# A change to a kernel

A Trainium2 kernel in raw Bass. Each change is traced through the code before it is run; then its result is given, and at the end why.

## The inputs

From the reference program:

~~~python
D_MODEL = 1024
BATCH = 1
SEQ = 256
DEPTH = 1
DEC_BATCH = 8
DEC_SEQ = 1
PAST_LEN = 2048
PAGE_SIZE = 128
A_WIDTH = D_MODEL // 2
A_HEADS = 8
A_HEAD_DIM = A_WIDTH // A_HEADS
B_WIDTH = D_MODEL - A_WIDTH
B_GROUPS = 8
MIX_WIDTH = A_WIDTH + B_WIDTH
IN_WIDTH = 2 * A_WIDTH + 3 * B_WIDTH
CHUNK = 128
CONV_W = 3
N_MEM = 256
X_HEADS = 4
X_HEAD_DIM = D_MODEL // X_HEADS
N_EXPERTS = 32
TOP_K = 4
D_EXPERT = D_MODEL
SWIGLU_LIMIT = 7.0
SWIGLU_ALPHA = 1.702
MOE_BLOCK = 128
EPS = 1e-5
kernel_name = "hybrid_spatialgate_shortconv_memxattn_moe_step"
_drawn_inputs = setup_inputs
def setup_inputs(seed: int = 0) -> dict:
    key = jax.random.key(seed)
    ks = jax.random.split(key, 32)
    f32 = jnp.float32
    nrm = lambda k, shape, s: jax.random.normal(k, shape, f32) * s
    gain = lambda k, shape: 1.0 + 0.05 * jax.random.normal(k, shape, f32)
    return {
        "x_prompt": nrm(ks[0], (BATCH, SEQ, D_MODEL), 1.0),
        "x_sample": nrm(ks[1], (DEC_BATCH, DEC_SEQ, D_MODEL), 1.0),
        "mem_prompt": nrm(ks[2], (BATCH, N_MEM, D_MODEL), 1.0),
        "cache_mem_k": nrm(ks[3], (DEPTH, DEC_BATCH, N_MEM, X_HEADS, X_HEAD_DIM), 1.0),
        "cache_mem_v": nrm(ks[4], (DEPTH, DEC_BATCH, N_MEM, X_HEADS, X_HEAD_DIM), 1.0),
        "state_conv": nrm(ks[5], (DEPTH, DEC_BATCH, CONV_W - 1, B_WIDTH), 1.0),
        "g_mix": gain(ks[6], (DEPTH, D_MODEL)),
        "w_in": nrm(ks[7], (DEPTH, D_MODEL, IN_WIDTH), D_MODEL ** -0.5),
        "g_v": gain(ks[8], (DEPTH, A_HEADS, A_HEAD_DIM)),
        "w_spatial": nrm(ks[9], (DEPTH, A_HEADS, CHUNK, CHUNK), CHUNK ** -0.5),
        "b_spatial": gain(ks[10], (DEPTH, A_HEADS, CHUNK)),
        "w_conv": nrm(ks[11], (DEPTH, CONV_W, B_WIDTH), CONV_W ** -0.5),
        "w_out": nrm(ks[12], (DEPTH, MIX_WIDTH, D_MODEL), MIX_WIDTH ** -0.5),
        "g_xattn": gain(ks[13], (DEPTH, D_MODEL)),
        "g_mem": gain(ks[14], (DEPTH, D_MODEL)),
        "w_q": nrm(ks[15], (DEPTH, D_MODEL, D_MODEL), D_MODEL ** -0.5),
        "w_k": nrm(ks[16], (DEPTH, D_MODEL, D_MODEL), D_MODEL ** -0.5),
        "w_v": nrm(ks[17], (DEPTH, D_MODEL, D_MODEL), D_MODEL ** -0.5),
        "w_xo": nrm(ks[18], (DEPTH, D_MODEL, D_MODEL), D_MODEL ** -0.5),
        "g_moe": gain(ks[19], (DEPTH, D_MODEL)),
        "w_router": nrm(ks[20], (DEPTH, D_MODEL, N_EXPERTS), D_MODEL ** -0.5),
        "b_router": nrm(ks[21], (DEPTH, N_EXPERTS), 0.01),
        "w_gate_up": nrm(ks[22], (DEPTH, N_EXPERTS, D_MODEL, 2 * D_EXPERT), D_MODEL ** -0.5),
        "b_gate_up": nrm(ks[23], (DEPTH, N_EXPERTS, 2 * D_EXPERT), 0.02),
        "w_down": nrm(ks[24], (DEPTH, N_EXPERTS, D_EXPERT, D_MODEL), D_EXPERT ** -0.5),
        "b_down": nrm(ks[25], (DEPTH, N_EXPERTS, D_MODEL), 0.02),
        "g_final": gain(ks[26], (D_MODEL,)),
    }
def setup_inputs(seed=0):
    import zlib
    import numpy as np
    out = dict(_drawn_inputs(seed))
    spreads = {}
    factors = {'g_xattn': 4.064, 'b_gate_up': 6.075, 'b_down': 7.036, 'b_router': 3.082}
    for name, (base, spread) in spreads.items():
        noise = np.random.default_rng([zlib.crc32(name.encode()), seed]).standard_normal(out[name].shape)
        drawn = base * np.exp(spread * noise) if base else spread * noise
        out[name] = __import__('jax').numpy.asarray(drawn.astype(out[name].dtype))
    for name, factor in factors.items():
        out[name] = (out[name] * factor).astype(out[name].dtype)
    return out
~~~

## The kernel

This version passes the check below. Parts that the changes do not touch are left out, as marked.

~~~python
from contextlib import ExitStack
import numpy as np
import concourse.bass as bass
from concourse import mybir
from concourse.alu_op_type import AluOpType as ALU
ACT = mybir.ActivationFunctionType
F32 = mybir.dt.float32
I32 = mybir.dt.int32
AX = mybir.AxisListType
P = 128
D = 1024
KT = D // P
NP_ = 256
NS = 8
T = NP_ + NS
TT = 3
NMEM = 256
HEADS = 4
NE = 32
TOPK = 4
SLOTS = 64
RING = 12
SLOT = 2048
EPS = 1e-5
LIMIT = 7.0
ALPHA = 1.702
PARAM_WIDTH = [("g_mix", 8), ("g_xattn", 8), ("g_mem", 8), ("g_moe", 8), ("g_final", 8), ("g_v", 4),
               ("w_conv", 12), ("w00", 4), ("state", 64), ("b_sp", 512), ("router", 256), ("b_router", 32),
               ("b_gu", 512)]
PARAM_AT = {}
# ... lines 31 to 34 left out
NPARAM = _at
NGAIN = PARAM_AT["g_v"][0]
IN_CHUNKS = [2, 3, 0, 1, 4, 5, 8, 9, 6, 7]
FRONT_CHUNKS = ([("w_k", c) for c in range(4)] + [("w_v", c) for c in range(4)]
# ... lines 39 to 41 left out
NF = len(FRONT_CHUNKS)
CHUNK_AT = {key: n for n, key in enumerate(FRONT_CHUNKS)}
GROUPS = ([("k", 0), ("k", 1), "mem_ssq"] + [("k", m) for m in range(2, 8)]
# ... lines 45 to 47 left out
          + [("sg", m) for m in range(4)] + [("in", m) for m in range(12, 16)]
          + [("out", m) for m in range(8)] + [("q", 0), "ssq1"] + [("q", m) for m in range(1, 8)]
          + [("s", t, h) for t in range(2) for h in range(2)] + ["sS"] + [("pT", h) for h in range(4)]
          + ["pST"] + [("o", m) for m in range(8)] + ["oS", "oST"] + [("xo", m) for m in range(8)]
          + ["lg", "ssq2", "lgT"] + [("htok", n) for n in range(6)] + ["rank", "gT"] + [("ga", n) for n in range(4)])
G = {name: n for n, name in enumerate(GROUPS)}
NG = len(GROUPS)
CONSTS = 11
def build(nc, x_t, mem_t, w_k, w_v, w_in, w_out, w_q, w_xo, kc, vc, w_gu, w_dn, params, ws_t,
# ... lines 57 to 59 left out
    with ExitStack() as ctx:
        def sb(name, shape, dt=F32):
            return ctx.enter_context(nc.sbuf_tensor(name, shape, dt))
        def sem(name):
            return ctx.enter_context(nc.semaphore(name))
        ring = sb("ring", [P, RING, SLOT])
        resid = sb("resid", [P, KT, T])
        par = sb("par", [P, NPARAM])
        ones = sb("ones", [P, P])
        ident = sb("ident", [P, P])
        before = sb("before", [P, P])
# ... lines 71 to 75 left out
        sixty4 = sb("sixty4", [P, 4])
        valid = sb("valid", [P, TT])
        eps = sb("eps", [P, 1])
        ssum = sb("ssum", [P, 3 * P])
        rstd_tok = sb("rstd_tok", [P, TT])
        rstd = sb("rstd", [P, 2, T])
        rank = sb("rank", [P, TT, NE])
        gate = sb("gate", [P, TT, NE])
        iters = sb("iters", [1, 1], I32)
        arena = sb("arena", [P, 20700])
        def view(at, *shape):
            n = int(np.prod(shape))
            v = arena[:, at:at + n]
            if len(shape) == 2:
                v = v.rearrange("p (a b) -> p a b", a=shape[0])
            elif len(shape) == 3:
                v = v.rearrange("p (a b c) -> p a b c", a=shape[0], b=shape[1])
            elif len(shape) == 4:
                v = v.rearrange("p (a b c d) -> p a b c d", a=shape[0], b=shape[1], c=shape[2])
            return v
# ... lines 96 to 102 left out
        probs = view(at, 2, 4, NMEM)
# ... lines 104 to 123 left out
        p_flat = view(sq_at, NS * 2 * HEADS * 32)
        s_s = view(at, NMEM)
        s_st = view(at + 256, 2, P)
# ... lines 127 to 133 left out
        lg = small[:, 384:480].rearrange("p (a b) -> p a b", a=TT)
        gt4 = small[:, 480:608].rearrange("p (a b) -> p a b", a=TT + 1)
        gt = gt4[:, 0:TT, :]
        eq = small[:, 608:704].rearrange("p (a b) -> p a b", a=TT)
        cum = small[:, 704:800].rearrange("p (a b) -> p a b", a=TT)
        ex = small[:, 800:896].rearrange("p (a b) -> p a b", a=TT)
        top8 = small[:, 896:920].rearrange("p (a b) -> p a b", a=TT)
        cnt3 = small[:, 920:923]
        gsum = small[:, 923:926]
# ... lines 143 to 145 left out
        att_m = small[:, 932:942]
        att_s = small[:, 942:952]
# ... lines 148 to 159 left out
        tb = view(2 * D, KT, 2 * SLOTS)
        sig = view(3 * D, KT, SLOTS)
# ... lines 162 to 167 left out
        ps = ctx.enter_context(nc.psum_tensor("ps", [P, 8, 512], F32))
        def bank(name):
            return ps[:, G[name] % 8, :]
        def par_of(name):
            a, b = PARAM_AT[name]
            return par[:, a:b]
# ... lines 174 to 180 left out
            sem(n) for n in ("x_in", "gains_in", "par_in", "ws_in", "bdn_in"))
        mem_in = [sem(f"mem_in{n}") for n in range(2)]
        landed = [sem(f"landed{n}") for n in range(RING)]
        kv_stored = sem("kv_stored")
        mix_stored = sem("mix_stored")
        y_stored = sem("y_stored")
        grp = sem("grp")
        emptied = sem("emptied")
        kc_used = sem("kc_used")
        vc_used = sem("vc_used")
        const_ready = sem("const_ready")
        pool_step = sem("pool_step")
        dve_step = sem("dve_step")
# ... lines 194 to 210 left out
        qd_ready = sem("qd_ready")
        pd_zero = sem("pd_zero")
        pd_ready = sem("pd_ready")
        s_exp = sem("s_exp")
        p_ready = sem("p_ready")
        os_ready = sem("os_ready")
        lt_zero = sem("lt_zero")
        ex_in = sem("ex_in")
        ex_out = sem("ex_out")
        sel_ready = sem("sel_ready")
# ... lines 221 to 226 left out
        p_built = sem("p_built")
# ... lines 228 to 233 left out
        t_read = sem("t_read")
        g_ready = sem("g_ready")
        u_ready = sem("u_ready")
        ug_ready = sem("ug_ready")
        sig_ready = sem("sig_ready")
# ... lines 239 to 241 left out
        side_filled = sem("side_filled")
        side_copied = sem("side_copied")
# ... lines 244 to 248 left out
        def front_free(eng, n):
            kind, c = FRONT_CHUNKS[n]
            if kind == "kc" and c < NS - 1:
                eng.wait_ge(kc_used, c + 1)
            elif kind == "vc" and c < NS - 1:
                eng.wait_ge(vc_used, c + 1)
            else:
                last = {"w_k": ("k", 2 * c + 1), "w_v": ("v", c, 1), "w_in": ("in", 2 * c + 1),
                        "w_out": ("out", 2 * c + 1), "w_q": ("q", 2 * c + 1), "w_xo": ("xo", 2 * c + 1),
                        "kc": "sS", "vc": "oS"}[kind]
                eng.wait_ge(grp, G[last] + 1)
        def front_uses(slot):
            return len(range(slot, NF, RING))
        def slot_of(c):
            return (NF + c) % RING
        def columns(t, first):
            quads = t[:].rearrange("p a (q c) -> p a q c", c=4)
            return quads[:, :, bass.ds(first, 1), :].rearrange("p a q c -> p a (q c)")
        def hot(t):
            return t[:].rearrange("p a (e s) -> p a e s", e=4)
        @block.sync
        def _(sp):
            for half in range(2):
                sp.dma_start(mem_raw[:, 4 * half:4 * half + 4, :], mem_t[:, 4 * half:4 * half + 4, :]).then_inc(mem_in[half], 16)
            for n, (kind, c) in enumerate(FRONT_CHUNKS):
                if n == 2:
                    sp.dma_start(resid[:], x_t).then_inc(x_in, 16)
                if n >= RING:
                    front_free(sp, n - RING)
                sp.dma_start(ring[:, n % RING, :], front_dram[kind][c]).then_inc(landed[n % RING], 16)
            def expert_chunk(e, c):
                dst = ring[:, slot_of(c), :]
                if c < 8:
                    src = w_gu[bass.ds(e, 1), c].rearrange("a p n -> (a p) n")
                else:
                    dst = dst.rearrange("p (k n) -> p k n", k=2)
                    src = w_dn[bass.ds(e, 1), 2 * (c - 8):2 * (c - 8) + 2].rearrange("a k p n -> p (a k) n")
                sp.dma_start(dst, src).then_inc(landed[slot_of(c)], 16)
            for c in range(RING):
                front_free(sp, NF - RING + c)
                expert_chunk(0, c)
            def expert_loads(e, expert):
                for c in range(RING):
                    if c == 7:
                        sp.wait_ge(gu_done, e)
                    elif c == 11:
                        sp.wait_ge(d_done, e)
                    else:
                        sp.wait_ge(w_used, e * 10 - 9 + (c if c < 7 else c - 1))
                    expert_chunk(expert, c)
            with sp.Fori(1, NE) as e:
                expert_loads(e, e)
            sp.wait_ge(iters_ready, 1)
            end = sp.value_load(iters[0:1, 0:1], min_val=4, max_val=20)
            with sp.If(end > 4):
                with sp.Fori(1, end >> 2) as again:
                    with sp.Fori(0, NE) as expert:
                        expert_loads(again * NE + expert, expert)
            for m in range(0, KT, 2):
                sp.wait_ge(y_done, m + 2)
                sp.dma_start(y_t[:, m:m + 2, :], resid[:, m:m + 2, :]).then_inc(y_stored, 16)
            sp.wait_ge(y_stored, 16 * KT // 2)
            sp.wait_ge(kv_stored, 32)
            sp.wait_ge(mix_stored, 48)
# ... lines 313 to 316 left out
            def step(ins, s=pool_step):
                counts[s.name] = counts.get(s.name, 0) + 1
                ins.then_inc(s, 1)
                pool.wait_ge(s, counts[s.name])
# ... lines 321 to 360 left out
            def build_w(first, number):
                nc.gpsimd.tensor_tensor(hot(w_hot), hot(p_hot), columns(gate, first).unsqueeze(3).to_broadcast([P, TT, 4, SLOTS]),
                                        ALU.mult).then_inc(w_built, 1)
                pool.wait_ge(w_built, number)
                nc.gpsimd.tensor_tensor(columns(rank, first), columns(rank, first),
                                        sixty4[:].unsqueeze(1).to_broadcast([P, TT, 4]), ALU.subtract).then_inc(rank_cut, 1)
                pool.wait_ge(rank_cut, number)
# ... lines 368 to 384 left out
        def _(act):
# ... lines 386 to 388 left out
            def emptied_by(name):
                act.wait_ge(emptied, G[name] + 1)
            def root(name, v, mean_of=D):
                act.wait_ge(grp, G[name] + 1)
                ins = nc.scalar.activation(v, bank(name)[:, 0:v.shape[-1]], ACT.Sqrt, bias=eps[:], scale=1.0 / mean_of)
                ins.then_inc(std_ready, 1)
# ... lines 395 to 429 left out
                emptied_by(("out", m))
                nc.scalar.activation(sq[:, m, :], resid[:, m, :], ACT.Square).then_inc(sq_ready, 1)
            root("ssq1", rstd[:, 0, :])
            for n in range(4):
                emptied_by(("s", n // 2, n % 2))
                v = probs[:, n // 2, 2 * (n % 2):2 * (n % 2) + 2, :]
                nc.scalar.activation(v, v, ACT.Exp, scale=1.0 / 16.0).then_inc(s_exp, 1)
            emptied_by("sS")
            nc.scalar.activation(s_s[:], s_s[:], ACT.Exp, scale=1.0 / 16.0).then_inc(s_exp, 1)
            act.wait_ge(grp, G["oS"] + 1)
            for m in range(KT):
                emptied_by(("xo", m))
                nc.scalar.activation(sq[:, m, :], resid[:, m, :], ACT.Square).then_inc(sq_ready, 1)
            root("ssq2", rstd_tok[:])
            act.wait_ge(late_zero, 1)
            act.wait_ge(rstd_ready, 4)
            for n in range(6):
                rows = P if n < 4 else NS
                act.wait_ge(grp, G[("htok", n)] + 1)
                nc.scalar.activation(h_tok[0:rows, n // 2, 512 * (n % 2):512 * (n % 2) + 512], bank(("htok", n))[0:rows],
                                     ACT.Copy, scale=rstd_tok[0:rows, n // 2:n // 2 + 1]).then_inc(tok_copied, 1)
            act.wait_ge(ex_in, 1)
            nc.scalar.activation(ex[:], ex[:], ACT.Exp).then_inc(ex_out, 1)
            act.wait_ge(late_zero, 5)
            act.dma_start(bdn[0:NE, :], b_down).then_inc(bdn_in, 16)
            act.wait_ge(iters_ready, 1)
            end = act.value_load(iters[0:1, 0:1], min_val=4, max_val=20)
            act.wait_ge(emptied, NG)
            with act.Fori(0, end) as it:
                for j in range(8):
# ... lines 460 to 465 left out
                    if i % 2 == 0:
                        act.wait_ge(side_filled, pos + 2)
                        nc.scalar.activation(g_hot[:, i // 2, :], ps[:, 5, 0:T], ACT.Copy).then_inc(side_copied, 1)
                        pos = pos + 1
                    act.wait_ge(side_filled, pos + 2)
                    nc.scalar.activation(xg[:, nxt, 2 * i:2 * i + 2, :], ps[:, 5, :].rearrange("p (a b) -> p a b", a=2),
                                         ACT.Copy).then_inc(side_copied, 1)
                    act.wait_ge(g_ready, e + 1)
                    nc.scalar.activation(sig[:], tb[:, :, 0:SLOTS], ACT.Sigmoid, scale=ALPHA).then_inc(sig_ready, 1)
                    act.wait_ge(d_done, e + 1)
                    row = SLOTS * (i % 2)
                    nc.scalar.activation(y_hot[row:row + 64, i // 2, 0:512], ps[0:64, 4, :], ACT.Copy)
# ... lines 478 to 485 left out
        def _(dve):
            for credit in (t_read, c_added):
                dve.sem_inc(credit, 1)
            TTN, TS, STT = nc.vector.tensor_tensor, nc.vector.tensor_scalar, nc.vector.scalar_tensor_tensor
            copy = nc.vector.tensor_copy
            steps = [0]
            def link(ins):
                steps[0] += 1
                ins.then_inc(dve_step, 1)
                dve.wait_ge(dve_step, steps[0])
            def filled(name, width=512):
                dve.wait_ge(grp, G[name] + 1)
                return bank(name)[:, 0:width]
            def bc(v, axis, shape):
                return v.unsqueeze(axis).to_broadcast(shape)
            def add_squares(src, m, first_square):
                if m == 0:
                    return
                dve.wait_ge(sq_ready, first_square + m)
                a = src[:, 0, :] if m == 1 else ssum[:, 0:T]
                ins = TTN(ssum[:, 0:T], a, src[:, m, :], ALU.add)
                if m < KT - 1:
                    link(ins)
                else:
                    ins.then_inc(sum_ready, 1)
            def inverse(n, v):
                dve.wait_ge(std_ready, n)
                nc.vector.reciprocal(v, v).then_inc(rstd_ready, 1)
                dve.wait_ge(rstd_ready, n)
            def build_p(quad):
                slots = slot_no[:].unsqueeze(1).unsqueeze(1).to_broadcast([P, TT, 4, SLOTS])
                ranks = columns(rank, quad).unsqueeze(3).to_broadcast([P, TT, 4, SLOTS])
                TTN(hot(p_hot), slots, ranks, ALU.is_equal).then_inc(p_built, 1)
# ... lines 519 to 529 left out
            def mem_key(m):
                TTN(k_fm[:, m, :], filled(("k", m), NMEM), rstd[:, 0, 0:NMEM], ALU.mult).then_inc(emptied, 2 if m == 2 else 1)
# ... lines 532 to 544 left out
            def projected(m, n=1):
                TTN(proj[:, m, :], filled(("in", m), T), rstd[:, n, :], ALU.mult).then_inc(emptied, 1)
# ... lines 547 to 602 left out
            for m in range(KT):
                TTN(q_fm[:, m, :], filled(("q", m), T), rstd[:, 0, :], ALU.mult).then_inc(emptied, 2 if m == 1 else 1)
            dve.wait_ge(qd_zero, 1)
            dve.wait_ge(emptied, G[("q", 7)] + 1)
            diag = q_diag.rearrange("p k s c -> p k (s c)")[:, :, 0:(NS - 1) * 33 + 1:33]
            copy(diag, q_fm[:, :, NP_:T]).then_inc(qd_ready, 1)
            for n in range(4):
                name = ("s", n // 2, n % 2)
                b = filled(name).rearrange("p (h c) -> p h c", h=2)
                top = att_m[:, 2 * n:2 * n + 2]
                link(nc.vector.tensor_reduce(top, b, AX.X, ALU.max))
                TTN(probs[:, n // 2, 2 * (n % 2):2 * (n % 2) + 2, :], b, bc(top, 2, [P, 2, NMEM]),
                    ALU.subtract).then_inc(emptied, 1)
            link(nc.vector.tensor_reduce(att_m[:, 8:9], filled("sS", NMEM), AX.X, ALU.max))
            TS(s_s[:], filled("sS", NMEM), att_m[:, 8:9], None, ALU.subtract).then_inc(emptied, 1)
            for n in range(4):
                dve.wait_ge(s_exp, n + 1)
                v = probs[:, n // 2, 2 * (n % 2):2 * (n % 2) + 2, :]
                total = att_s[:, 2 * n:2 * n + 2]
                link(nc.vector.tensor_reduce(total, v, AX.X, ALU.add))
                link(nc.vector.reciprocal(total, total))
                TTN(v, v, bc(total, 2, [P, 2, NMEM]), ALU.mult).then_inc(p_ready, 1)
            dve.wait_ge(s_exp, 5)
            link(nc.vector.tensor_reduce(att_s[:, 8:9], s_s[:], AX.X, ALU.add))
            link(nc.vector.reciprocal(att_s[:, 8:9], att_s[:, 8:9]))
            TS(s_s[:], s_s[:], att_s[:, 8:9], None, ALU.mult).then_inc(p_ready, 1)
            dve.wait_ge(kv_stored, 32)
            for h in range(HEADS):
                copy(probs_t[:, h, :, :], filled(("pT", h)).rearrange("p (m q) -> p m q", m=2)).then_inc(emptied, 1)
            copy(s_st[:], filled("pST", 256).rearrange("p (m r) -> p m r", m=2)).then_inc(emptied, 1)
            dve.wait_ge(pd_zero, 1)
            dve.wait_ge(emptied, G["pST"] + 1)
            for mt in range(2):
                for h in range(HEADS):
                    flat = p_flat[:, (mt * HEADS + h) * 32:(mt * HEADS + h) * 32 + (NS - 1) * 257 + 1:257]
                    copy(flat, s_st[:, mt, 32 * h:32 * h + NS]).then_inc(pd_ready, 1)
            for m in range(KT):
                copy(o_fm[:, m, 0:NP_], filled(("o", m), NP_)).then_inc(emptied, 1)
            copy(o_s[:], filled("oS", NMEM)).then_inc(emptied, 1)
            b = filled("oST", 256).rearrange("p (k h c) -> p h k c", k=2, h=HEADS)
            o_heads = o_fm.rearrange("p (h k) t -> p h k t", h=HEADS)
            for k in range(2):
                ins = copy(o_heads[:, :, k, NP_:T], b[:, :, k, 0:NS])
                ins.then_inc(os_ready if k == 0 else emptied, 1)
            for m in range(KT):
                TTN(resid[:, m, :], resid[:, m, :], filled(("xo", m), T), ALU.add).then_inc(emptied, 1)
                dve.wait_ge(emptied, G[("xo", m)] + 1)
                TS(h_fm[:, m, :], resid[:, m, :], par_of("g_moe")[:, m:m + 1], None, ALU.mult).then_inc(h_ready, 1)
# ... lines 651 to 656 left out
            for t in range(TT):
                b = filled("lgT", 96)[:, NE * t:NE * t + NE]
                ins = STT(lg[:, t, :], b, rstd_tok[:, t:t + 1], par_of("b_router"), ALU.mult, ALU.add)
                if t < TT - 1:
                    ins.then_inc(dve_step, 1)
                    steps[0] += 1
                else:
                    ins.then_inc(emptied, 2)
            dve.wait_ge(dve_step, steps[0])
            dve.wait_ge(emptied, G["lgT"] + 1)
            for t in range(TT):
                link(nc.vector.max(top8[:, t, :], lg[:, t, :]))
            TTN(ex[:], lg[:], top8[:, :, 0:1].to_broadcast([P, TT, NE]), ALU.subtract).then_inc(ex_in, 1)
            fourth = top8[:, :, TOPK - 1:TOPK].to_broadcast([P, TT, NE])
            link(TTN(gt[:], lg[:], fourth, ALU.is_gt))
            link(TTN(eq[:], lg[:], fourth, ALU.is_equal))
            link(nc.vector.tensor_reduce(cnt3, gt[:], AX.X, ALU.add))
            link(TS(cnt3, cnt3, -1.0, float(TOPK), ALU.mult, ALU.add))
            for t in range(TT):
                link(nc.vector.tensor_tensor_scan(cum[:, t, :], ones[:, 0:NE], eq[:, t, :], 0.0, ALU.mult, ALU.add))
            link(TTN(cum[:], cum[:], bc(cnt3, 2, [P, TT, NE]), ALU.is_le))
            link(TTN(eq[:], eq[:], cum[:], ALU.mult))
            link(TTN(gt[:], gt[:], eq[:], ALU.add))
            dve.wait_ge(ex_out, 1)
            link(TTN(ex[:], ex[:], gt[:], ALU.mult))
            TTN(gt[:], gt[:], bc(valid[:], 2, [P, TT, NE]), ALU.mult).then_inc(sel_ready, 1)
            link(nc.vector.tensor_reduce(gsum, ex[:], AX.X, ALU.add))
            link(nc.vector.reciprocal(gsum, gsum))
            link(TTN(gsum, gsum, valid[:], ALU.mult))
            TTN(gate[:], ex[:], bc(gsum, 2, [P, TT, NE]), ALU.mult).then_inc(gate_ready, 1)
            dve.wait_ge(sel_ready, 1)
            b = filled("rank", 128)
            link(STT(rank[:], b[:, 0:96].rearrange("p (a e) -> p a e", a=TT), 1.0, gt[:], ALU.add, ALU.mult))
            TS(rank[:], rank[:], -1.0, None, ALU.add).then_inc(rank_ready, 1)
            dve.wait_ge(rank_ready, 1)
            build_p(0)
            nc.vector.tensor_reduce(cmax, b[:, 96:128], AX.X, ALU.max).then_inc(emptied, 7)
            dve.wait_ge(emptied, G["rank"] + 1)
            link(TTN(over, limits[:], cmax.to_broadcast([P, 4]), ALU.is_lt))
# ... lines 696 to 702 left out
            def combine(n, m):
                dve.wait_ge(c_filled, n + 1)
                TTN(resid[:, m, :], resid[:, m, :], ps[:, 6 + m % 2, 0:T], ALU.add).then_inc(c_added, 1)
            dve.wait_ge(iters_ready, 1)
            end = dve.value_load(iters[0:1, 0:1], min_val=4, max_val=20)
            with dve.Fori(0, end) as it:
                expert0 = (it & 3) * 8
                for j in range(8):
                    e, i, quad = it * 8 + j, j % 4, it * 2 + j // 4
                    if i == 0:
                        dve.wait_ge(side_filled, quad * 6 + 1)
                        dve.wait_ge(rank_cut, quad + 1)
                        build_p((quad + 1) & 7)
                    dve.wait_ge(c_added, e * 4 + 1)
                    for r in range(2):
                        combine(e * 4 + r, 4 * (i % 2) + r)
                    dve.wait_ge(t_done, e + 2)
                    turned = ps[:, 2:4, :].rearrange("p a (k h s) -> p (a k) h s", h=2, s=SLOTS)
                    both = tb.rearrange("p k (h s) -> p k h s", h=2)
                    for h in range(2):
                        bias = b_gu[:, bass.ds(expert0 + j, 1), h, :].rearrange("p a m -> p (a m)")
                        TTN(both[:, :, h, :], turned[:, :, h, :], bc(bias, 2, [P, KT, SLOTS]),
                            ALU.add).then_inc(t_read, 1)
                    gate_v, up_v = tb[:, :, 0:SLOTS], tb[:, :, SLOTS:2 * SLOTS]
                    dve.wait_ge(t_read, e * 2 + 3)
                    TS(gate_v, gate_v, LIMIT, None, ALU.min).then_inc(g_ready, 1)
                    TS(up_v, up_v, LIMIT, -LIMIT, ALU.min, ALU.max).then_inc(u_ready, 1)
                    dve.wait_ge(u_ready, e + 1)
                    dve.wait_ge(g_ready, e + 1)
                    STT(up_v, up_v, 1.0, gate_v, ALU.add, ALU.mult).then_inc(ug_ready, 1)
                    for r in range(2, 4):
                        combine(e * 4 + r, 4 * (i % 2) + r)
                    dve.wait_ge(sig_ready, e + 1)
                    dve.wait_ge(ug_ready, e + 1)
                    TTN(hid[:], up_v, sig[:], ALU.mult).then_inc(hid_ready, 1)
            dve.wait_ge(c_added, end * 32 + 1)
            for m in range(KT):
                dve.wait_ge(c_filled, end * 32 + m + 1)
                TTN(resid[:, m, :], resid[:, m, :], ps[:, (0, 1, 2, 3, 5, 6, 7, 4)[m], 0:T], ALU.add).then_inc(c_added, 1)
                if m:
                    add_squares(h_fm, m - 1, 20)
# ... lines 744 to 750 left out
        def _(pe):
# ... lines 752 to 754 left out
            def begin(name):
                if G[name] >= 8:
                    before_it = GROUPS[G[name] - 8]
                    if before_it[0] == "htok":
                        pe.wait_ge(tok_copied, before_it[1] + 1)
                    else:
                        pe.wait_ge(emptied, G[name] - 7)
                return bank(name)
            def chunk(key):
                n = CHUNK_AT[key]
                pe.wait_ge(landed[n % RING], 16 * (n // RING + 1))
                return ring[:, n % RING, :]
            def sum_squares(name, n, width, token_tiles=0):
                b = begin(name)
                pe.wait_ge(sum_ready, n)
                if width:
                    last = mm(b[:, 0:width], ones[:], ssum[:, 0:width], start=True, stop=True)
                for t in range(token_tiles):
                    last = mm(b[:, width + t:width + t + 1], ssum[:, P * t:P * t + P], ones[:, 0:1], start=True, stop=True)
                last.then_inc(grp, 1)
            def project(kind, m, source, c=None, ready=None):
                w = chunk((kind, m // 2)).rearrange("p (k n) -> p k n", k=KT)
                b = begin((kind if c is None else c, m))
                src = source(0)
                width = src.shape[-1]
                for k in range(KT):
                    if ready is not None:
                        pe.wait_ge(ready[0], ready[1] + k + 1)
                    last = mm(b[:, 0:width], w[:, k, P * (m % 2):P * (m % 2) + P], source(k),
                              start=(k == 0), stop=(k == KT - 1))
                last.then_inc(grp, 1)
            for m in range(KT):
                project("w_k", m, lambda k: mem[:, k, :], "k", (mem_ready, 0) if m == 0 else None)
                if m == 1:
                    pe.wait_ge(const_ready, CONSTS)
                    sum_squares("mem_ssq", 1, NMEM, 2)
            for c in range(4):
# ... lines 792 to 800 left out
            def gained(k):
                return h_fm[:, k, :]
# ... lines 803 to 830 left out
            def mixed(k):
                return proj[:, k if k < 4 else 8 + k, :]
# ... lines 833 to 852 left out
            for t in range(NS):
                keys = chunk(("kc", t)).rearrange("p (k n) -> p k n", k=KT)
                for dk in range(2):
                    for h in range(HEADS):
                        last = mm(b[32 * h:32 * h + 32, 0:NMEM], q_diag[:, 2 * h + dk, t, :], keys[:, 2 * h + dk, :],
                                  start=(t == 0 and dk == 0), stop=(t == NS - 1 and dk == 1),
                                  tile_position=(0, 32 * h))
                last.then_inc(kc_used if t < NS - 1 else grp, 1)
            for h in range(HEADS):
                b = begin(("pT", h))
                for mt in range(2):
                    for t in range(2):
                        pe.wait_ge(p_ready, 2 * t + h // 2 + 1)
                        last = turn(b[:, 256 * mt + P * t:256 * mt + P * t + P], probs[:, t, h, P * mt:P * mt + P], ident[:])
                last.then_inc(grp, 1)
            b = begin("pST")
            pe.wait_ge(p_ready, 5)
            for mt in range(2):
                last = turn(b[:, P * mt:P * mt + P], s_s[:, P * mt:P * mt + P], ident[:])
            last.then_inc(grp, 1)
            for m in range(KT):
                b = begin(("o", m))
                pe.wait_ge(emptied, G[("pT", m // 2)] + 1)
                for mt in range(2):
                    last = mm(b[:, 0:NP_], v_mem[:, mt, P * m:P * m + P], probs_t[:, m // 2, mt, :],
                              start=(mt == 0), stop=(mt == 1))
                last.then_inc(grp, 1)
            b = begin("oS")
            pe.wait_ge(pd_ready, 8)
            for t in range(NS):
                values = chunk(("vc", t)).rearrange("p (m n) -> p m n", m=2)
# ... lines 884 to 929 left out
            def gather(b, n):
                for half in range(2):
                    f = 2 * n + half
                    for t in range(TT):
                        last = mm(b[:, 256 * half:256 * half + 256], h_tok[:, t, P * f:P * f + P], p_hot[:, t, :],
                                  start=(t == 0), stop=(t == TT - 1))
                return last
# ... lines 937 to 943 left out
            def combine(n, r, m, pair, biased=False):
                if r == 0:
                    pe.wait_ge(c_added, n + 1)
                elif r >= 2:
                    pe.wait_ge(c_added, n + r - 1 + 1)
                if biased:
                    mm(ps[:, 6 + m % 2, 0:T], bdn[:, P * m:P * m + P], gate_t[:], start=True, stop=False)
                mm(ps[:, 6 + m % 2, 0:T], y_hot[:, pair, P * m:P * m + P], g_hot[:, pair, :],
                   start=not biased, stop=True).then_inc(c_filled, 1)
            pe.wait_ge(iters_ready, 1)
            end = pe.value_load(iters[0:1, 0:1], min_val=4, max_val=20)
            with pe.Fori(0, end) as it:
                for j in range(8):
                    e, i, cur = it * 8 + j, j % 4, j // 4
                    quad = it * 2 + cur
                    def expert_chunk(c):
                        s = slot_of(c)
                        pe.wait_ge(landed[s], e * 16 + 16 * (front_uses(s) + 1))
                        return ring[:, s, :]
# ... lines 963 to 985 left out
                    if i == 2:
                        pe.wait_ge(y_copied, quad * 4 + 3)
                    biased = j in (4, 5)
                    if j == 4:
                        pe.wait_ge(gates_zero, it + 1)
                    for r in range(2):
                        combine(e * 4, r, 4 * (i % 2) + r, pair, biased)
                    pe.wait_ge(side_copied, pos + 1)
                    pe.wait_ge(p_built, quad + 2)
                    gather(ps[:, 5, :], i).then_inc(side_filled, 1)
                    pe.wait_ge(gu_copied, e + 2)
                    pe.wait_ge(t_read, e * 2 + 1)
                    for f in range(KT):
                        last = turn(ps[:, 2 + f // 4, P * (f % 4):P * (f % 4) + P], gu_sb[:, P * f:P * f + P], ident[:])
                    last.then_inc(t_done, 1)
                    for r in range(2, 4):
                        combine(e * 4, r, 4 * (i % 2) + r, pair, biased)
                    pe.wait_ge(hid_ready, e + 1)
                    pe.wait_ge(y_copied, e + 1)
# ... lines 1005 to 1020 left out
def feature_major(a):
    return np.ascontiguousarray(a.reshape(a.shape[0], -1, P).transpose(2, 1, 0))
def weight_chunks(w):
    k, n = w.shape[0] // P, w.shape[1] // 256
    return np.ascontiguousarray(w.reshape(k, P, n, 256).transpose(2, 1, 0, 3)).reshape(n, P, k * 256)
def kernel(**inputs):
# ... lines 1027 to 1058 left out
    for name, v in arrays.items():
        given[f"in_{name}"] = np.ascontiguousarray(v)
        args.append(nc.dram_tensor(f"in_{name}", v.shape, F32, kind="ExternalInput").ap())
    for name, shape in outs.items():
        args.append(nc.dram_tensor(f"out_{name}", shape, F32, kind="ExternalOutput").ap())
# ... lines 1064 to 1075 left out
~~~

## The check

Each version is built for the chip and then run in the instruction-level simulator with its race detector on. The run must end, and the outputs must be finite and agree with the reference within bounds. A version can fail by a data race, a semaphore race, a deadlock, NaN or inf, wrong values, a read of memory that it has not written, or a refusal by the build. The simulator fills memory that was never written with NaN and refuses most reads of bytes that still belong to an earlier tile.

## Change 1, to the kernel above

~~~diff
--- before.py
+++ after.py
@@ -48,7 +48,7 @@
           + [("sg", m) for m in range(4)] + [("in", m) for m in range(12, 16)]
           + [("out", m) for m in range(8)] + [("q", 0), "ssq1"] + [("q", m) for m in range(1, 8)]
           + [("s", t, h) for t in range(2) for h in range(2)] + ["sS"] + [("pT", h) for h in range(4)]
-          + ["pST"] + [("o", m) for m in range(8)] + ["oS", "oST"] + [("xo", m) for m in range(8)]
+          + [("o", m) for m in range(4)] + ["pST"] + [("o", m) for m in range(4, 8)] + ["oS", "oST"] + [("xo", m) for m in range(8)]
           + ["lg", "ssq2", "lgT"] + [("htok", n) for n in range(6)] + ["rank", "gT"] + [("ga", n) for n in range(4)])
 G = {name: n for n, name in enumerate(GROUPS)}
 NG = len(GROUPS)
@@ -76,6 +76,7 @@
         sixty4 = sb("sixty4", [P, 4])
         valid = sb("valid", [P, TT])
         eps = sb("eps", [P, 1])
+        warm = sb("warm", [P, 1])
         ssum = sb("ssum", [P, 3 * P])
         rstd_tok = sb("rstd_tok", [P, TT])
         rstd = sb("rstd", [P, 2, T])
@@ -181,6 +182,7 @@
             sem(n) for n in ("x_in", "gains_in", "par_in", "ws_in", "bdn_in"))
         mem_in = [sem(f"mem_in{n}") for n in range(2)]
         landed = [sem(f"landed{n}") for n in range(RING)]
+        half_landed = sem("half_landed")
         kv_stored = sem("kv_stored")
         mix_stored = sem("mix_stored")
         y_stored = sem("y_stored")
@@ -211,8 +213,8 @@
         qd_ready = sem("qd_ready")
         pd_zero = sem("pd_zero")
         pd_ready = sem("pd_ready")
+        max_ready = sem("max_ready")
         s_exp = sem("s_exp")
-        p_ready = sem("p_ready")
         os_ready = sem("os_ready")
         lt_zero = sem("lt_zero")
         ex_in = sem("ex_in")
@@ -270,9 +272,13 @@
         def _(sp):
             for half in range(2):
                 sp.dma_start(mem_raw[:, 4 * half:4 * half + 4, :], mem_t[:, 4 * half:4 * half + 4, :]).then_inc(mem_in[half], 16)
+                sp.dma_start(ring[:, 0, 1024 * half:1024 * half + 1024],
+                             w_k[0, :, 1024 * half:1024 * half + 1024]).then_inc(landed[0] if half else half_landed, 16)
             for n, (kind, c) in enumerate(FRONT_CHUNKS):
                 if n == 2:
                     sp.dma_start(resid[:], x_t).then_inc(x_in, 16)
+                if n == 0:
+                    continue
                 if n >= RING:
                     front_free(sp, n - RING)
                 sp.dma_start(ring[:, n % RING, :], front_dram[kind][c]).then_inc(landed[n % RING], 16)
@@ -430,26 +436,34 @@
                 emptied_by(("out", m))
                 nc.scalar.activation(sq[:, m, :], resid[:, m, :], ACT.Square).then_inc(sq_ready, 1)
             root("ssq1", rstd[:, 0, :])
+            nc.scalar.activation(warm[:], eps[:], ACT.Exp)
             for n in range(4):
-                emptied_by(("s", n // 2, n % 2))
-                v = probs[:, n // 2, 2 * (n % 2):2 * (n % 2) + 2, :]
-                nc.scalar.activation(v, v, ACT.Exp, scale=1.0 / 16.0).then_inc(s_exp, 1)
-            emptied_by("sS")
-            nc.scalar.activation(s_s[:], s_s[:], ACT.Exp, scale=1.0 / 16.0).then_inc(s_exp, 1)
+                act.wait_ge(max_ready, n + 1)
+                for hh in range(2):
+                    h = 2 * (n % 2) + hh
+                    ins = nc.scalar.activation(probs[:, n // 2, h, :], bank(("s", n // 2, n % 2))[:, NMEM * hh:NMEM * hh + NMEM],
+                                               ACT.Exp, bias=att_m[:, 2 * n + hh:2 * n + hh + 1], scale=1.0 / 16.0,
+                                               accum_out=att_s[:, 2 * n + hh:2 * n + hh + 1])
+                ins.then_inc(s_exp, 1)
+            act.wait_ge(max_ready, 5)
+            nc.scalar.activation(s_s[:], bank("sS")[:, 0:NMEM], ACT.Exp, bias=att_m[:, 8:9], scale=1.0 / 16.0,
+                                 accum_out=att_s[:, 8:9]).then_inc(s_exp, 1)
             act.wait_ge(grp, G["oS"] + 1)
             for m in range(KT):
                 emptied_by(("xo", m))
                 nc.scalar.activation(sq[:, m, :], resid[:, m, :], ACT.Square).then_inc(sq_ready, 1)
             root("ssq2", rstd_tok[:])
+            nc.scalar.activation(warm[:], eps[:], ACT.Exp)
             act.wait_ge(late_zero, 1)
             act.wait_ge(rstd_ready, 4)
             for n in range(6):
                 rows = P if n < 4 else NS
+                if n == 3:
+                    act.wait_ge(ex_in, 1)
+                    nc.scalar.activation(ex[:], ex[:], ACT.Exp).then_inc(ex_out, 1)
                 act.wait_ge(grp, G[("htok", n)] + 1)
                 nc.scalar.activation(h_tok[0:rows, n // 2, 512 * (n % 2):512 * (n % 2) + 512], bank(("htok", n))[0:rows],
                                      ACT.Copy, scale=rstd_tok[0:rows, n // 2:n // 2 + 1]).then_inc(tok_copied, 1)
-            act.wait_ge(ex_in, 1)
-            nc.scalar.activation(ex[:], ex[:], ACT.Exp).then_inc(ex_out, 1)
             act.wait_ge(late_zero, 5)
             act.dma_start(bdn[0:NE, :], b_down).then_inc(bdn_in, 16)
             act.wait_ge(iters_ready, 1)
@@ -467,11 +481,11 @@
                         act.wait_ge(side_filled, pos + 2)
                         nc.scalar.activation(g_hot[:, i // 2, :], ps[:, 5, 0:T], ACT.Copy).then_inc(side_copied, 1)
                         pos = pos + 1
+                    act.wait_ge(g_ready, e + 1)
+                    nc.scalar.activation(sig[:], tb[:, :, 0:SLOTS], ACT.Sigmoid, scale=ALPHA).then_inc(sig_ready, 1)
                     act.wait_ge(side_filled, pos + 2)
                     nc.scalar.activation(xg[:, nxt, 2 * i:2 * i + 2, :], ps[:, 5, :].rearrange("p (a b) -> p a b", a=2),
                                          ACT.Copy).then_inc(side_copied, 1)
-                    act.wait_ge(g_ready, e + 1)
-                    nc.scalar.activation(sig[:], tb[:, :, 0:SLOTS], ACT.Sigmoid, scale=ALPHA).then_inc(sig_ready, 1)
                     act.wait_ge(d_done, e + 1)
                     row = SLOTS * (i % 2)
                     nc.scalar.activation(y_hot[row:row + 64, i // 2, 0:512], ps[0:64, 4, :], ACT.Copy)
@@ -606,37 +620,40 @@
             dve.wait_ge(emptied, G[("q", 7)] + 1)
             diag = q_diag.rearrange("p k s c -> p k (s c)")[:, :, 0:(NS - 1) * 33 + 1:33]
             copy(diag, q_fm[:, :, NP_:T]).then_inc(qd_ready, 1)
+            def normalise(n):
+                dve.wait_ge(s_exp, n + 1)
+                link(nc.vector.reciprocal(att_s[:, 2 * n:2 * n + 2], att_s[:, 2 * n:2 * n + 2]))
+                for hh in range(2):
+                    v = probs[:, n // 2, 2 * (n % 2) + hh, :]
+                    TS(v, v, att_s[:, 2 * n + hh:2 * n + hh + 1], None, ALU.mult).then_inc(
+                        emptied if hh else dve_step, 1)
+                steps[0] += 1
             for n in range(4):
-                name = ("s", n // 2, n % 2)
-                b = filled(name).rearrange("p (h c) -> p h c", h=2)
+                b = filled(("s", n // 2, n % 2)).rearrange("p (h c) -> p h c", h=2)
                 top = att_m[:, 2 * n:2 * n + 2]
                 link(nc.vector.tensor_reduce(top, b, AX.X, ALU.max))
-                TTN(probs[:, n // 2, 2 * (n % 2):2 * (n % 2) + 2, :], b, bc(top, 2, [P, 2, NMEM]),
-                    ALU.subtract).then_inc(emptied, 1)
+                TS(top, top, -1.0 / 16.0, None, ALU.mult).then_inc(max_ready, 1)
+            for n in range(2):
+                normalise(n)
             link(nc.vector.tensor_reduce(att_m[:, 8:9], filled("sS", NMEM), AX.X, ALU.max))
-            TS(s_s[:], filled("sS", NMEM), att_m[:, 8:9], None, ALU.subtract).then_inc(emptied, 1)
-            for n in range(4):
-                dve.wait_ge(s_exp, n + 1)
-                v = probs[:, n // 2, 2 * (n % 2):2 * (n % 2) + 2, :]
-                total = att_s[:, 2 * n:2 * n + 2]
-                link(nc.vector.tensor_reduce(total, v, AX.X, ALU.add))
-                link(nc.vector.reciprocal(total, total))
-                TTN(v, v, bc(total, 2, [P, 2, NMEM]), ALU.mult).then_inc(p_ready, 1)
+            TS(att_m[:, 8:9], att_m[:, 8:9], -1.0 / 16.0, None, ALU.mult).then_inc(max_ready, 1)
+            for n in range(2, 4):
+                normalise(n)
             dve.wait_ge(s_exp, 5)
-            link(nc.vector.tensor_reduce(att_s[:, 8:9], s_s[:], AX.X, ALU.add))
             link(nc.vector.reciprocal(att_s[:, 8:9], att_s[:, 8:9]))
-            TS(s_s[:], s_s[:], att_s[:, 8:9], None, ALU.mult).then_inc(p_ready, 1)
+            TS(s_s[:], s_s[:], att_s[:, 8:9], None, ALU.mult).then_inc(emptied, 1)
             dve.wait_ge(kv_stored, 32)
             for h in range(HEADS):
                 copy(probs_t[:, h, :, :], filled(("pT", h)).rearrange("p (m q) -> p m q", m=2)).then_inc(emptied, 1)
-            copy(s_st[:], filled("pST", 256).rearrange("p (m r) -> p m r", m=2)).then_inc(emptied, 1)
-            dve.wait_ge(pd_zero, 1)
-            dve.wait_ge(emptied, G["pST"] + 1)
-            for mt in range(2):
-                for h in range(HEADS):
-                    flat = p_flat[:, (mt * HEADS + h) * 32:(mt * HEADS + h) * 32 + (NS - 1) * 257 + 1:257]
-                    copy(flat, s_st[:, mt, 32 * h:32 * h + NS]).then_inc(pd_ready, 1)
-            for m in range(KT):
+            for m in range(KT):
+                if m == 4:
+                    copy(s_st[:], filled("pST", 256).rearrange("p (m r) -> p m r", m=2)).then_inc(emptied, 1)
+                    dve.wait_ge(pd_zero, 1)
+                    dve.wait_ge(emptied, G["pST"] + 1)
+                    for mt in range(2):
+                        for h in range(HEADS):
+                            flat = p_flat[:, (mt * HEADS + h) * 32:(mt * HEADS + h) * 32 + (NS - 1) * 257 + 1:257]
+                            copy(flat, s_st[:, mt, 32 * h:32 * h + NS]).then_inc(pd_ready, 1)
                 copy(o_fm[:, m, 0:NP_], filled(("o", m), NP_)).then_inc(emptied, 1)
             copy(o_s[:], filled("oS", NMEM)).then_inc(emptied, 1)
             b = filled("oST", 256).rearrange("p (k h c) -> p h k c", k=2, h=HEADS)
@@ -665,7 +682,10 @@
             dve.wait_ge(dve_step, steps[0])
             dve.wait_ge(emptied, G["lgT"] + 1)
             for t in range(TT):
-                link(nc.vector.max(top8[:, t, :], lg[:, t, :]))
+                ins = nc.vector.max(top8[:, t, :], lg[:, t, :])
+                ins.then_inc(dve_step, 1)
+            steps[0] += TT
+            dve.wait_ge(dve_step, steps[0])
             TTN(ex[:], lg[:], top8[:, :, 0:1].to_broadcast([P, TT, NE]), ALU.subtract).then_inc(ex_in, 1)
             fourth = top8[:, :, TOPK - 1:TOPK].to_broadcast([P, TT, NE])
             link(TTN(gt[:], lg[:], fourth, ALU.is_gt))
@@ -673,16 +693,20 @@
             link(nc.vector.tensor_reduce(cnt3, gt[:], AX.X, ALU.add))
             link(TS(cnt3, cnt3, -1.0, float(TOPK), ALU.mult, ALU.add))
             for t in range(TT):
-                link(nc.vector.tensor_tensor_scan(cum[:, t, :], ones[:, 0:NE], eq[:, t, :], 0.0, ALU.mult, ALU.add))
+                ins = (nc.vector.tensor_tensor_scan(cum[:, t, :], ones[:, 0:NE], eq[:, t, :], 0.0, ALU.mult, ALU.add))
+                ins.then_inc(dve_step, 1)
+            steps[0] += TT
+            dve.wait_ge(dve_step, steps[0])
             link(TTN(cum[:], cum[:], bc(cnt3, 2, [P, TT, NE]), ALU.is_le))
             link(TTN(eq[:], eq[:], cum[:], ALU.mult))
             link(TTN(gt[:], gt[:], eq[:], ALU.add))
+            TTN(gt[:], gt[:], bc(valid[:], 2, [P, TT, NE]), ALU.mult).then_inc(sel_ready, 1)
+            dve.wait_ge(sel_ready, 1)
             dve.wait_ge(ex_out, 1)
             link(TTN(ex[:], ex[:], gt[:], ALU.mult))
-            TTN(gt[:], gt[:], bc(valid[:], 2, [P, TT, NE]), ALU.mult).then_inc(sel_ready, 1)
             link(nc.vector.tensor_reduce(gsum, ex[:], AX.X, ALU.add))
+            link(TS(gsum, gsum, 0.5, None, ALU.max))
             link(nc.vector.reciprocal(gsum, gsum))
-            link(TTN(gsum, gsum, valid[:], ALU.mult))
             TTN(gate[:], ex[:], bc(gsum, 2, [P, TT, NE]), ALU.mult).then_inc(gate_ready, 1)
             dve.wait_ge(sel_ready, 1)
             b = filled("rank", 128)
@@ -719,22 +743,24 @@
                     dve.wait_ge(t_done, e + 2)
                     turned = ps[:, 2:4, :].rearrange("p a (k h s) -> p (a k) h s", h=2, s=SLOTS)
                     both = tb.rearrange("p k (h s) -> p k h s", h=2)
+                    gate_v, up_v = tb[:, :, 0:SLOTS], tb[:, :, SLOTS:2 * SLOTS]
                     for h in range(2):
                         bias = b_gu[:, bass.ds(expert0 + j, 1), h, :].rearrange("p a m -> p (a m)")
                         TTN(both[:, :, h, :], turned[:, :, h, :], bc(bias, 2, [P, KT, SLOTS]),
                             ALU.add).then_inc(t_read, 1)
-                    gate_v, up_v = tb[:, :, 0:SLOTS], tb[:, :, SLOTS:2 * SLOTS]
-                    dve.wait_ge(t_read, e * 2 + 3)
-                    TS(gate_v, gate_v, LIMIT, None, ALU.min).then_inc(g_ready, 1)
-                    TS(up_v, up_v, LIMIT, -LIMIT, ALU.min, ALU.max).then_inc(u_ready, 1)
+                        dve.wait_ge(t_read, e * 2 + 2 + h)
+                        if h == 0:
+                            TS(gate_v, gate_v, LIMIT, None, ALU.min).then_inc(g_ready, 1)
+                        else:
+                            TS(up_v, up_v, LIMIT, -LIMIT, ALU.min, ALU.max).then_inc(u_ready, 1)
                     dve.wait_ge(u_ready, e + 1)
                     dve.wait_ge(g_ready, e + 1)
                     STT(up_v, up_v, 1.0, gate_v, ALU.add, ALU.mult).then_inc(ug_ready, 1)
-                    for r in range(2, 4):
-                        combine(e * 4 + r, 4 * (i % 2) + r)
                     dve.wait_ge(sig_ready, e + 1)
                     dve.wait_ge(ug_ready, e + 1)
                     TTN(hid[:], up_v, sig[:], ALU.mult).then_inc(hid_ready, 1)
+                    for r in range(2, 4):
+                        combine(e * 4 + r, 4 * (i % 2) + r)
             dve.wait_ge(c_added, end * 32 + 1)
             for m in range(KT):
                 dve.wait_ge(c_filled, end * 32 + m + 1)
@@ -773,16 +799,22 @@
                     last = mm(b[:, width + t:width + t + 1], ssum[:, P * t:P * t + P], ones[:, 0:1], start=True, stop=True)
                 last.then_inc(grp, 1)
             def project(kind, m, source, c=None, ready=None):
-                w = chunk((kind, m // 2)).rearrange("p (k n) -> p k n", k=KT)
+                first = (kind, m) == ("w_k", 0)
+                w = (ring[:, 0, :] if first else chunk((kind, m // 2))).rearrange("p (k n) -> p k n", k=KT)
                 b = begin((kind if c is None else c, m))
                 src = source(0)
                 width = src.shape[-1]
                 for k in range(KT):
+                    if first and k % 4 == 0:
+                        pe.wait_ge(half_landed if k == 0 else landed[0], 16)
                     if ready is not None:
                         pe.wait_ge(ready[0], ready[1] + k + 1)
                     last = mm(b[:, 0:width], w[:, k, P * (m % 2):P * (m % 2) + P], source(k),
                               start=(k == 0), stop=(k == KT - 1))
                 last.then_inc(grp, 1)
+            pe.wait_ge(const_ready, 3)
+            for _ in range(12):
+                mm(ps[:, 7, 0:P], ones[:], ones[:], start=True, stop=True)
             for m in range(KT):
                 project("w_k", m, lambda k: mem[:, k, :], "k", (mem_ready, 0) if m == 0 else None)
                 if m == 1:
@@ -862,15 +894,16 @@
                 b = begin(("pT", h))
                 for mt in range(2):
                     for t in range(2):
-                        pe.wait_ge(p_ready, 2 * t + h // 2 + 1)
+                        pe.wait_ge(emptied, G[("s", t, h // 2)] + 1)
                         last = turn(b[:, 256 * mt + P * t:256 * mt + P * t + P], probs[:, t, h, P * mt:P * mt + P], ident[:])
                 last.then_inc(grp, 1)
-            b = begin("pST")
-            pe.wait_ge(p_ready, 5)
-            for mt in range(2):
-                last = turn(b[:, P * mt:P * mt + P], s_s[:, P * mt:P * mt + P], ident[:])
-            last.then_inc(grp, 1)
-            for m in range(KT):
+            for m in range(KT):
+                if m == 4:
+                    b = begin("pST")
+                    pe.wait_ge(emptied, G["sS"] + 1)
+                    for mt in range(2):
+                        last = turn(b[:, P * mt:P * mt + P], s_s[:, P * mt:P * mt + P], ident[:])
+                    last.then_inc(grp, 1)
                 b = begin(("o", m))
                 pe.wait_ge(emptied, G[("pT", m // 2)] + 1)
                 for mt in range(2):
@@ -990,14 +1023,14 @@
                         pe.wait_ge(gates_zero, it + 1)
                     for r in range(2):
                         combine(e * 4, r, 4 * (i % 2) + r, pair, biased)
-                    pe.wait_ge(side_copied, pos + 1)
-                    pe.wait_ge(p_built, quad + 2)
-                    gather(ps[:, 5, :], i).then_inc(side_filled, 1)
                     pe.wait_ge(gu_copied, e + 2)
                     pe.wait_ge(t_read, e * 2 + 1)
                     for f in range(KT):
                         last = turn(ps[:, 2 + f // 4, P * (f % 4):P * (f % 4) + P], gu_sb[:, P * f:P * f + P], ident[:])
                     last.then_inc(t_done, 1)
+                    pe.wait_ge(side_copied, pos + 1)
+                    pe.wait_ge(p_built, quad + 2)
+                    gather(ps[:, 5, :], i).then_inc(side_filled, 1)
                     for r in range(2, 4):
                         combine(e * 4, r, 4 * (i % 2) + r, pair, biased)
                     pe.wait_ge(hid_ready, e + 1)
~~~

### Trace

1. The hunks, in diff order.
   - `GROUPS`: `pST` moves behind `("o",3)`.
   - New `warm` [P,1], `half_landed` and `max_ready`; `p_ready` removed.
   - SP: slot 0 loads in two halves.
   - ACT front: Exp reads the score banks with `bias` and `accum_out`; two `warm` Exps; the router Exp moves between `htok` 2 and 3.
   - ACT loop: Sigmoid precedes the `xg` copy.
   - DVE attention: `normalise`; the `pST` copy moves into the `o` loop.
   - DVE router: batched waits, `gt` masked earlier, `gsum` floored at 0.5.
   - DVE loop: clamp per half; combines r=2,3 move after `hid`.
   - PE: split first projection, 12 warm matmuls in bank 7, `emptied` replaces `p_ready`, `pST` moves, and gather moves behind the transposes.

2. Do the group numbers still match the order of increments? Let x = G["sS"]. The s groups are x-4..x-1, pT x+1..x+4, o0..o3 x+5..x+8, pST x+9, o4..o7 x+10..x+13, oS x+14. PE issues pT, o0–o3, pST at `m == 4`, then o4–o7. DVE empties s0, s1, s2, s3, sS, four pT, o0–o3, pST, o4–o7. Both follow the list. Bank reuse: pT3 needs emptied x-3, which is s0 done; o3 needs x+1, which is sS; pST needs x+2, which is pT0; oS needs x+7, which is o1. Each is produced before DVE waits for the new group.

3. Score banks. DVE reduces the bank behind `filled`, `link`s, then scales `top` with `.then_inc(max_ready, 1)`. ACT waits n+1 = 1..4, then 5 for sS. DVE's PSUM read is over by then, and DVE goes to the next bank, so there is no collision. `emptied` for s0 comes only from `normalise(0)`, behind `s_exp` 1, so PE cannot overwrite a bank that ACT reads. ACT's bias is -max/16 with scale 1/16, giving exp((x-max)/16) as before. `accum_out` gives the sum over 256 columns per head, and each instruction has its own column; `att_s` is written before the reciprocal because DVE waits for `s_exp` first. All 128 sS rows come from 32-row matmuls, one 32-row part for each of the four heads.

4. Can `normalise` release too early? For n=0: reciprocal linked, TS hh=0 adds to `dve_step`, TS hh=1 adds to `emptied`, and `steps[0] += 1` accounts for the former. The next `link` waits for the total including it. PE reads head 0 behind `emptied` only. The Trainium skill's PSUM page calls the VectorE queue strict FIFO, and its VectorE page says a following op does not start until the pipe empties, while warning that this is no same-engine visibility fence. Here the reader is PE, behind a completion increment of the later instruction. The printed `y_hot` copy on ACT likewise leaves its first half without an increment, and ACT's hh=0 Exp before `s_exp` has the same shape. Heads 0 and 1 are disjoint, so no same-engine read depends on the order. A small risk about the detector remains, with no unordered pair shown.

5. Deadlock around sS? DVE runs `normalise(0)`, `normalise(1)` before waiting for sS. Those need `max_ready` 1, 2 and ACT, not PE's sS. PE's `begin("sS")` needs emptied x-7, long met by the q groups. It progresses.

6. Moving `pST`. `s_s` is ordered for PE by `emptied` x+1, `p_flat` for oS by `pd_ready` 8. `o_fm[0:4]` can now be written before PE reads `s_s`; the offset of `o_fm` is in left-out lines, so an overlap cannot be tested. Whether `o_fm` and `s_st` are disjoint cannot be read from the printed offsets either.

7. Slot 0. Columns 0:1024 are k = 0..3 of 8×256, and `half_landed` 16 is waited at k=0; `landed[0]` 16 at k=4. Each semaphore has one DMA for that value, so no mixed completion. `landed[0]` still receives one 16 for use 0, and the n==0 load is skipped, so later targets hold. Refill waits for `("k",1)`, behind both halves.

8. Warm matmuls. `ones` is read behind `const_ready` 3; the order of the constants on the pool is left out. Bank 7 is first used by `("k",6)`, index 7, on PE with `start=True`; nobody reads the warm result. `warm` is ACT-only, and `eps` was already read by `root`.

9. Router. ACT at n=3 waits `ex_in`, which needs lgT; lgT precedes every htok in `grp`, and DVE needs no `tok_copied` before it. No cycle. Three `max` ops and three scans add 3 each to `dve_step`, matched by `steps[0] += TT`. `gt` is masked, waited through `sel_ready`, then multiplies `ex`. A valid row sums to at least 1, so the 0.5 floor is inactive; an invalid row with finite logits gives 0 times 2 = 0, as the old mask did. `rank` reads the same masked `gt`.

10. Expert loop, DVE. `t_read` starts at 1. At e=0 the halves reach 2 and 3, waits 2 and 3; at e=5, 12 and 13. The gate clamp follows its own half, and ACT's Sigmoid reads columns 0:64 while DVE fills 64:128, disjoint. The next write to the gate half follows `sig_ready` e+1. `hid` has `sig_ready` and `ug_ready`.

11. Combines. `c_added` starts at 1. PE's r=2 waits 4e+2, r=3 waits 4e+3, both supplied by DVE's r=0,1 before `t_done`. At e+1, r=0 waits 4e+5, supplied after `hid`. `hid` needs Sigmoid, which needs `g_ready`, which needs the transposes, which no longer follow the gather. No cycle: PE waits `hid_ready` after issuing its r=2,3 matmuls, and DVE finds `c_filled`. Banks 6 and 7 are protected by the same counts.

12. Gather and ACT. For even i, the `g_hot` copy precedes Sigmoid, so PE's `side_copied` pos+1 is met without the Sigmoid. For odd i it is the preceding expert's `xg` copy. For quad 1, DVE waits `side_filled` 7, which comes from the gather at e=3; that gather needs `p_built` 2, made at e=0, and nothing from DVE at e=4. At the last trip the same holds. The guard of `gu_sb` against its next write is in left-out lines; whether it leaned on the old gather order cannot be read.

13. Weighing. No printed line leads to a failure. The riskiest new access is ACT's direct read of the score banks with `att_m` as bias; `act.wait_ge(max_ready, n + 1)` and the late `emptied` in `normalise` close it. Unseen arena offsets, the constant order and the `gu_sb` guard leave some doubt. The forecast is a pass.

Verdict before the run: it passes the check (chance of passing: 82 in 100).

### Result

The version passed the check.

## Why change 1 passed

A near version produced NaN or inf:

~~~text
NonfiniteError: arena has 120 nonfinite elements, 31.25%
~~~

From that version to this one:

~~~diff
--- before.py
+++ after.py
@@ -706,6 +706,6 @@
             link(TTN(ex[:], ex[:], gt[:], ALU.mult))
             link(nc.vector.tensor_reduce(gsum, ex[:], AX.X, ALU.add))
+            link(TS(gsum, gsum, 0.5, None, ALU.max))
             link(nc.vector.reciprocal(gsum, gsum))
-            link(TTN(gsum, gsum, valid[:], ALU.mult))
             TTN(gate[:], ex[:], bc(gsum, 2, [P, TT, NE]), ALU.mult).then_inc(gate_ready, 1)
             dve.wait_ge(sel_ready, 1)
~~~

The easiest place to break is the gate normaliser. In the first kernel `ex` was multiplied by `gt` before `valid` masked `gt`. A padding row therefore kept its selected entries, so `gsum` stayed positive, and the later multiply by `valid` zeroed its reciprocal.

After the change `gt` is masked first. A padding row of `ex` is then all zero, and so is its sum. The line `link(TS(gsum, gsum, 0.5, None, ALU.max))` stands before the reciprocal: 0 becomes 0.5, the reciprocal is 2, and the gate is 0 × 2 = 0. A valid row keeps its largest logit, whose term is exp(0) = 1, so its sum is at least 1 and the floor changes nothing.

The near version lacks the floor and takes the reciprocal of 0, giving inf. `TTN(gsum, gsum, valid[:], ALU.mult)` cannot repair that, since inf × 0 is NaN. The message fits: `gsum` is `small[:, 923:926]`, 128 × 3 = 384 elements. The third token tile holds 8 real rows, so 120 are padding, and 120/384 = 31.25%. The message names only `arena`; the flagged instruction is likely the multiply by `valid`, the first to read the nonfinite values in `gsum`. The rule is arithmetic in the code.

The trace in hindsight. The forecast was right. Step 9 decided it: "A valid row sums to at least 1, so the 0.5 floor is inactive; an invalid row with finite logits gives 0 times 2 = 0". It did not say that the reciprocal of 0 would follow without the floor, and step 13 ranked the score-bank read as riskiest instead.



Steps 6, 8 and 12 left doubts on unseen lines: the `o_fm` offset, the order of the constants and the `gu_sb` guard. The pass shows that none of them fails this check. It does not show what those lines say, and it settles nothing about the chip.

To carry over. When a padding mask is moved ahead of a sum that is then inverted, check what the fully masked rows sum to, and that a floor stands before the reciprocal: a mask multiplied in afterwards turns inf into NaN, not 0.
